# A change to a kernel

A Trainium2 kernel in Tile. Each change is traced through the code before it is run; then its result is given, and at the end why.

## The inputs

From the reference program:

~~~python
D_MODEL = 1024
BATCH = 1
SEQ = 512
DEPTH = 2
GRID_W = 64
NA_HEADS = 8
NA_HEAD_DIM = 64
NA_WIDTH = NA_HEADS * NA_HEAD_DIM
NA_ROWS = 8
NA_COLS = 16
Q_BLOCK_COLS = 16
KEY_BAND_COLS = Q_BLOCK_COLS + NA_COLS
N_COL_BLOCKS = GRID_W // Q_BLOCK_COLS
F_GROUPS = 4
F_GROUP_DIM = 128
F_WIDTH = F_GROUPS * F_GROUP_DIM
IN_COLS = 3 * NA_WIDTH + F_WIDTH + 2 * D_MODEL
D_FF = 2816
RMS_EPS = 1e-6
kernel_name = "hybrid_na_fnet_macaron_encoder"
_drawn_inputs = setup_inputs
def setup_inputs(seed: int = 0) -> dict:
    key = jax.random.key(seed)
    ks = jax.random.split(key, 20)
    L, D, F = DEPTH, D_MODEL, D_FF
    def w(k, shape, fan_in, mult=1.0):
        return jax.random.normal(k, shape, jnp.float32) * (mult * fan_in ** -0.5)
    def gain(k, shape):
        return 1.0 + 0.05 * jax.random.normal(k, shape, jnp.float32)
    return {
        "x": jax.random.normal(ks[0], (BATCH, SEQ, D), jnp.float32),
        "ffn1_norm": gain(ks[1], (L, D)),
        "ffn1_w_in": w(ks[2], (L, D, 2 * F), D),
        "ffn1_w_out": w(ks[3], (L, F, D), F),
        "mix_norm": gain(ks[4], (L, D)),
        "mix_w_in": w(ks[5], (L, D, IN_COLS), D),
        "mix_gate_bias": 0.1 * jax.random.normal(ks[6], (L, 2, D), jnp.float32),
        "na_rpb": 0.5 * jax.random.normal(ks[7], (L, NA_HEADS, 2 * NA_ROWS - 1, 2 * NA_COLS - 1), jnp.float32),
        "na_w_out": w(ks[8], (L, NA_WIDTH, D), NA_WIDTH),
        "f_w_out": w(ks[9], (L, F_WIDTH, D), F_WIDTH),
        "mix_w_o": w(ks[10], (L, D, D), D),
        "ffn2_norm": gain(ks[11], (L, D)),
        "ffn2_w_in": w(ks[12], (L, D, 2 * F), D),
        "ffn2_w_out": w(ks[13], (L, F, D), F),
        "final_norm": gain(ks[14], (D,)),
    }
def setup_inputs(seed=0):
    import zlib
    import numpy as np
    out = dict(_drawn_inputs(seed))
    spreads = {}
    factors = {'mix_gate_bias': 2.792}
    for name, (base, spread) in spreads.items():
        noise = np.random.default_rng([zlib.crc32(name.encode()), seed]).standard_normal(out[name].shape)
        drawn = base * np.exp(spread * noise) if base else spread * noise
        out[name] = __import__('jax').numpy.asarray(drawn.astype(out[name].dtype))
    for name, factor in factors.items():
        out[name] = (out[name] * factor).astype(out[name].dtype)
    return out
~~~

## The kernel

This version passes the check below. Parts that the changes do not touch are left out, as marked.

~~~python
from contextlib import ExitStack, nullcontext
import numpy as np
import concourse.bass as bass
import concourse.tile as tile
from concourse import mybir
from concourse._compat import with_exitstack
F32 = mybir.dt.float32
F32R = mybir.dt.float32r
BF16 = mybir.dt.bfloat16
I32 = mybir.dt.int32
AF = mybir.ActivationFunctionType
ALU = mybir.AluOpType
AX = mybir.AxisListType
P = 128
D = 1024
T = 512
L = 2
DT = D // P
TB = T // P
# ... lines 20 to 26 left out
AHEAD = 2
# ... lines 28 to 33 left out
def _granules():
    names, at = [], {}
    def put(*key):
        at[key] = len(names)
        names.append(key)
# ... lines 39 to 77 left out
):
    nc = tc.nc
    V, S, G, PE = nc.vector, nc.scalar, nc.gpsimd, nc.tensor
# ... lines 81 to 83 left out
    wp = ctx.enter_context(tc.tile_pool(name="wp", bufs=1))
    kp = ctx.enter_context(tc.tile_pool(name="kp", bufs=1))
    pp = ctx.enter_context(tc.tile_pool(name="pp", bufs=8, space=bass.MemoryType.PSUM))
# ... lines 87 to 91 left out
    def slot(dt=F32, s="k", shape=(4, 256)):
        return kp.tile([P, *shape], dt, tag="k", name=nm(s), bufs=23)
    def hilo(s):
        t = slot(F32R, s, (2, T))
        return t[:, 0, :], t[:, 1, :]
    def bank(s="ps"):
        return pp.tile([P, T], F32, tag="ps", name=nm(s))
    def pair(s="ps"):
        return [bank(s), bank(s)]
    x = cp.tile([P, TB, D], F32, tag="x", name="x")
# ... lines 102 to 106 left out
    warm = slot(BF16, "warm", (T,))
    V.memset(warm, 0.0)
    S.activation(warm[:, 0:1], ones, AF.Tanh)
# ... lines 110 to 112 left out
    class Raw:
        def __init__(self, key, n=1024, plus=None):
            self.key, self.n, self.plus, self.t = key, n, plus, None
        def load(self, parts=1):
            if self.t is None:
# ... lines 118 to 123 left out
    class Item:
# ... lines 125 to 135 left out
        def prep(self, nxt):
            n = self.raw.n
            hi = wp.tile([P, 1024], F32R, tag="whi", name=nm("whi"), bufs=3)[:, 0:n]
# ... lines 139 to 141 left out
            if self.neg:
                S.activation(hi, t, AF.Copy, scale=-1.0)
                self.last = V.scalar_tensor_tensor(lo, t, -1.0, hi.bitcast(F32), ALU.mult, ALU.subtract)
            else:
                for c in range(0, n, n // self.parts):
                    cs = slice(c, c + n // self.parts)
                    S.activation(hi[:, cs], t[:, cs], AF.Copy)
                    if nxt:
                        nxt.summed()
                    self.last = V.tensor_tensor(lo[:, cs], t[:, cs], hi[:, cs].bitcast(F32), ALU.subtract)
# ... lines 152 to 154 left out
    def stage_items():
        items, st = [], 0
        def add(*a, **k):
            items.append(Item(*a, stage=st, **k))
# ... lines 159 to 216 left out
    class Stream:
# ... lines 218 to 222 left out
        def fetch(self, to):
            n = len(self.items)
            while self.loaded < min(to, n) and self.items[self.loaded].stage <= self.stage:
                self.items[self.loaded].load()
                self.loaded += 1
        def prep(self, to):
            n = len(self.items)
            while self.prepped < min(to, n) and self.items[self.prepped].stage <= self.stage:
                self.fetch(self.prepped + self.depth)
                ahead = self.items[self.prepped + 1 : min(self.prepped + 2, self.loaded)]
                self.items[self.prepped].prep(ahead[0] if ahead else None)
# ... lines 234 to 239 left out
        def next(self, ahead=AHEAD):
            self.prep(self.pos + 1 + ahead)
            it = self.items[self.pos]
            self.pos += 1
            return it.out
    ws = Stream()
    raw_pool = [None]
    def mm3(ps, lh, ll, rh, rl, start, stop, again=False):
        PE.matmul(ps, lh, rh, start=start, stop=False, skip_group_check=again)
        PE.matmul(ps, lh, rl, start=False, stop=False, skip_group_check=again)
        PE.matmul(ps, ll, rh, start=False, stop=stop, skip_group_check=again)
    def split(hi, lo, src, scale=None):
        if scale is None:
            S.activation(hi, src, AF.Copy)
            V.tensor_tensor(lo, src, hi.bitcast(F32), ALU.subtract)
            return
        S.activation(hi, src, AF.Copy, scale=scale)
        V.scalar_tensor_tensor(lo, src, scale, hi.bitcast(F32), ALU.mult, ALU.subtract)
# ... lines 258 to 268 left out
    class Norm:
# ... lines 270 to 278 left out
        def squares(self, i, j, bs=(0, 1)):
            for tb in [2 * j + b for b in bs]:
                junk = sp.tile([P, T], BF16, tag="junk", name=nm("junk"), bufs=2)
                k = 4 * i + tb
                S.activation(junk, x[:, tb, i * T : (i + 1) * T], AF.Square, accum_out=self.ssq[:, k : k + 1])
        def tiles(self, i):
            if self.h[i] is None:
                self.h[i] = np_.tile([P, 4, T], F32R, tag="xh", name=nm("xh"), bufs=2)
                self.l[i] = np_.tile([P, 4, T], F32R, tag="xl", name=nm("xl"), bufs=2)
        def given(self, i, k, src):
            self.tiles(i)
            g = self.gain(4 * i + k)
            split(self.h[i][:, k, :], self.l[i][:, k, :], src, g)
            for j in range(2):
                if (i, j) not in self.raw:
                    self.raw[i, j] = slot(F32, "xr")
                V.tensor_scalar(self.raw[i, j][:, k, :], src[:, j * 256 : (j + 1) * 256], g, None, ALU.mult)
        def later(self, *quads):
            self.due += quads
        def settle(self):
            while self.due:
                self.quad(*self.due.pop(0))
        def quad(self, i, j):
            self.quad_high(i, j)()
        def quad_high(self, i, j):
# ... lines 304 to 306 left out
            raw = self.raw[i, j] = slot(F32, "xr")
            for k2 in range(2):
# ... lines 309 to 313 left out
                for k in range(2):
                    kt = 2 * k2 + k
                    S.activation(raw[:, kt, :], tr[:, k, :], AF.Copy, scale=self.gain(4 * i + kt))
            S.activation(hq, raw, AF.Copy)
            return lambda: V.tensor_tensor(lq, raw, hq.bitcast(F32), ALU.subtract)
# ... lines 319 to 321 left out
        def terms(self, tb):
            e, f = small("e", 1), small("ef", 1)
            V.tensor_scalar(e, self.ssq[:, tb : tb + 1], 1.0 / D, EPS, ALU.mult, ALU.add)
            V.tensor_scalar(f, e, -0.5, None, ALU.mult)
            return e, f
        def inverse(self, tb, e, f):
            b = self.ssq[:, 4 + tb : 5 + tb]
            q, mh, r, t = small("sq", 1), small("mh", 1), small("inv", 1), small("rt", 1)
            self.inv[tb] = r
            S.activation(q, b, AF.Sqrt, scale=1.0 / D, bias=e)
            yield
            V.tensor_scalar(mh, b, -0.5 / D, f, ALU.mult, ALU.add)
            V.reciprocal(r, q)
            yield
            V.tensor_scalar(t, r, r, mh, ALU.mult, ALU.mult)
            V.tensor_scalar(r, t, 1.5, r, ALU.add, ALU.mult)
            yield
        def inverses(self, a):
# ... lines 340 to 343 left out
            yield
            V.tensor_scalar(ms, ms, 1.0 / D, EPS, ALU.mult, ALU.add)
            S.activation(q, ms, AF.Sqrt)
            yield
            V.reciprocal(r, q)
            yield
            V.tensor_tensor(t, r, r, ALU.mult)
            yield
            V.scalar_tensor_tensor(t, t, -0.5, ms, ALU.mult, ALU.mult)
            yield
            V.scalar_tensor_tensor(r, t, 1.5, r, ALU.add, ALU.mult)
            yield
# ... lines 356 to 364 left out
        def rstd_steps(self):
# ... lines 366 to 369 left out
            S.activation(q, ms, AF.Sqrt)
            yield
# ... lines 372 to 375 left out
            yield
# ... lines 377 to 381 left out
        def spread(self, R):
# ... lines 383 to 385 left out
            src = bass.AP(tensor=row.tensor, offset=row.offset, ap=[[0, P], [1, T]])
            G.dma_start(out=R, in_=src)
    def late_low(parts, again=False):
        for ps, lh, ll, rh, _, start, _ in parts:
            PE.matmul(ps, lh, rh, start=start, stop=False, skip_group_check=again)
            PE.matmul(ps, ll, rh, start=False, stop=False, skip_group_check=again)
        for ps, lh, _, _, rl, _, stop in parts:
            PE.matmul(ps, lh, rl, start=False, stop=stop, skip_group_check=again)
    def product(ps, acts, kts, start, stop=True, again=False, hook=None, by_block=False, ahead=AHEAD):
        h, l, off = acts
        n = (len(kts) + 1) // 2
        def granule(i, w, b):
            res = []
            for k, kt in enumerate(kts[2 * i : 2 * i + 2]):
                c, z = slice(off + b * P, off + (b + 1) * P), slice(k * T, (k + 1) * T)
                res.append((
# ... lines 402 to 405 left out
        if by_block:
            w = [ws.next() for _ in range(n)]
# ... lines 408 to 411 left out
        for i in range(n):
            w = ws.next(AHEAD if i < n - 1 else ahead)
# ... lines 414 to 420 left out
    def product_T(ps, acts, start):
        h, l, off = acts
        c = slice(off, off + 256)
        wh, wl = ws.next()
        for part in range(2):
            for m in range(2):
                to = ps[:, m * 256 : (m + 1) * 256]
                for k in range(4):
                    z = slice(k * 256 + m * P, k * 256 + (m + 1) * P)
                    if part:
                        PE.matmul(to, wl[:, z], h[:, k, c], start=False, stop=k == 3, skip_group_check=True)
                    else:
                        one = start and m == 0 and k == 0
                        PE.matmul(to, wh[:, z], h[:, k, c], start=one, stop=False, skip_group_check=True)
                        PE.matmul(to, wh[:, z], l[:, k, c], start=False, stop=False, skip_group_check=True)
# ... lines 436 to 438 left out
    def parts(src, s):
        h, l = slot(F32R, s + "h"), slot(F32R, s + "l")
        split(h, l, src)
        return h, l, 0
    K4 = list(range(4))
    def snap(ps):
        t = slot(F32, "sn", (2, T))
        for b in range(2):
            S.activation(t[:, b, :], ps[b], AF.Copy)
        return t
    def less(ps, t):
        for b in range(2):
            res = V.tensor_tensor(t[:, b, :], ps[b], t[:, b, :], ALU.subtract)
        return res
    def combos(norm, t4):
# ... lines 454 to 459 left out
        def combine(m):
            p, a, b, op = {
                5: ((0, 0), (0, 0), (0, 1), ALU.subtract),
                7: ((0, 1), (0, 1), (1, 1), ALU.subtract),
                6: ((0, 0), (1, 1), (0, 0), ALU.add),
                4: ((1, 0), (1, 0), (0, 0), ALU.subtract),
            }[m]
            V.tensor_tensor(raw[p], raw[a], raw[b], op)
            yield
            if m != 4 or not t4:
                acts[m] = (slot(F32R, f"t{m}h"), slot(F32R, f"t{m}l"), 0)
            h, l, _ = acts[m]
            S.activation(h, raw[p], AF.Copy)
            yield
            V.tensor_tensor(l, raw[p], h.bitcast(F32), ALU.subtract)
            yield
        return acts, combine
    def stage_ffn(norm, nxt, late):
        hx, lx = norm.h, norm.l
        at = {}
        def at_tile(h, j, c):
            if (h, j, c) not in at:
                at[h, j, c] = slot(F32, "at")
            return at[h, j, c]
        def to_at(a, j, f0, n):
            for q in range(0, n, 2):
# ... lines 486 to 491 left out
                if places[1] == (h, c, i + 1):
                    S.activation(at_tile(h, j, c)[:, i : i + 2, :], tr, AF.Copy)
                else:
                    for k, (h, c, i) in enumerate(places):
                        S.activation(at_tile(h, j, c)[:, i, :], tr[:, k, :], AF.Copy)
# ... lines 497 to 500 left out
        def plain(kt, w, kk, js):
            wh, wl = w
            c = slice(kk * T, (kk + 1) * T)
            i, k = divmod(kt, 4)
            parts = []
            for j in js:
                for b in range(2):
                    t = slice((2 * j + b) * P, (2 * j + b + 1) * P)
                    parts.append((pcl[j][b], hx[i][:, k, t], lx[i][:, k, t], wh[:, c], wl[:, c], kt == 0, kt == DT - 1))
# ... lines 510 to 514 left out
        if first:
            for g in range(2):
                w = ws.next()
                for kk in range(2):
                    plain(2 * g + kk, w, kk, (0, 1))
            w2 = [ws.next(), ws.next()]
# ... lines 521 to 524 left out
            with tc.manual_schedule(engines={mybir.EngineType.DVE, mybir.EngineType.Activation}):
                b11, b12, b21, b22 = raw[0, 0], raw[0, 1], raw[1, 0], raw[1, 1]
                V.tensor_tensor(b11, b11, b12, ALU.subtract)
                V.tensor_tensor(b12, b12, b22, ALU.subtract)
# ... lines 529 to 533 left out
                V.tensor_tensor(b21, b21, b22, ALU.subtract)
                acts[6] = parts(b22, "t2")
                ws.prep(ws.pos + 3)
# ... lines 537 to 540 left out
        def plain_out():
            for j in range(2):
                th = slot(F32, "th", (2, 256))
                for b in range(2):
                    c = 2 * j + b
                    S.activation(th[:, b, :], pcl[j][b][:, 0:256], AF.Tanh, scale=norm.rh[:, c : c + 1])
# ... lines 547 to 551 left out
                late_at.append((th, j, 0, 2))
        def settle_at():
            while late_at:
                to_at(*late_at.pop(0))
        def gate(g, j):
            th = slot(F32, "th", (2, T))
            for b in range(2):
                c = 2 * j + b
                S.activation(th[:, b, :], g[:, b, :], AF.Tanh, scale=norm.rh[:, c : c + 1])
# ... lines 561 to 568 left out
        def hl(src, c, s):
            n = len(CHUNK[0][c])
            h, l = slot(F32R, s + "h"), slot(F32R, s + "l")
            split(h[:, 0:n, :], l[:, 0:n, :], src)
# ... lines 573 to 576 left out
        def update(ps, i, j, sign, bs=(0, 1)):
# ... lines 578 to 581 left out
        for c in range(3):
            steps.append((1, c, lambda c=c: part(0, 0, c)))
        for c in range(3):
            steps.append((2, c, lambda c=c: part(1, 0, c)))
        for c in range(3):
            steps.append((5, c, lambda c=c: comb(part(0, 0, c), part(0, 0, c), part(0, 1, c), ALU.subtract)))
            steps.append((6, c, lambda c=c: comb(part(0, 0, c), part(0, 0, c), part(1, 1, c), ALU.add)))
            steps.append((7, c, lambda c=c: comb(part(0, 1, c), part(0, 1, c), part(1, 1, c), ALU.subtract)))
            steps.append((3, c, lambda c=c: part(1, 1, c)))
        for c in range(3):
            steps.append((4, c, lambda c=c: comb(part(1, 0, c), part(1, 0, c), part(0, 0, c), ALU.subtract)))
# ... lines 593 to 610 left out
        def half_gate(g, j):
            r = R[:, j * 256 : (j + 1) * 256].unsqueeze(1).to_broadcast([P, 2, 256])
            th = slot(F32, "th", (2, 256))
            V.tensor_tensor(g, g, r, ALU.mult)
            S.activation(th, g, AF.Tanh, scale=0.5)
            V.scalar_tensor_tensor(g, th, 1.0, g, ALU.add, ALU.mult)
            return r
        def half_times(g, r, u, to, j):
            V.tensor_tensor(to, u, r, ALU.mult)
            V.tensor_tensor(at_tile(0, j, 0)[:, 0:2, :], g, to, ALU.mult)
        def first_block():
            f0 = 2
            def snap_T(ps):
                t = slot(F32, "sn", (2, 256))
                S.activation(t, ps.rearrange("p (m t) -> p m t", m=2), AF.Copy)
                return t
            def less_T(ps, t):
                V.tensor_tensor(t, ps.rearrange("p (m t) -> p m t", m=2), t, ALU.subtract)
# ... lines 629 to 632 left out
            if len(norm.due) == 2:
                norm.quad(*norm.due.pop(0))
# ... lines 635 to 639 left out
            sb = snap(pb)
# ... lines 641 to 660 left out
            less(pa, sb)
# ... lines 662 to 666 left out
            times(z2, [sb[:, 0, :], sb[:, 1, :]], 1)
# ... lines 668 to 675 left out
            late_at.extend([(z2, 1, f0, 4), (z1, 0, f0, 4)])
        if not first:
            R = slot(F32, "R", (2, T))[:, 0, :]
            first_block()
        for jb in range(0 if first else 1, NB):
            f0 = 2 + 4 * jb
            if first and jb == 0:
                with tc.manual_schedule(engines={mybir.EngineType.DVE, mybir.EngineType.Activation}):
# ... lines 684 to 692 left out
                    sb = snap(pb)
                    norm.rstd()
            else:
                pa, pb, s1, sb = two(jb)
# ... lines 697 to 706 left out
            less(pa, sb)
# ... lines 708 to 710 left out
            times(z2, [sb[:, 0, :], sb[:, 1, :]], 1)
# ... lines 712 to 717 left out
        if late or nxt.mix:
            tc.keep_in_program_order(S.activation(small("sq", 1), ones, AF.Sqrt))
        ps = {}
        for i, (m, c, _) in enumerate(steps):
# ... lines 722 to 727 left out
            if m == 4 and c == 0 and nxt.mix:
                make(i + 2)
                ws.finish_stage()
                swap_pools(1)
            product(
                ps[key], made.pop(i), list(range(len(CHUNK[0][c]))), c == 0 and m in (1, 2, 3, 5, 7), c == 2,
# ... lines 734 to 750 left out
            if m == 4 and c == 0 and late:
                gf[0] = slot(F32, "gf", (D,))
# ... lines 753 to 774 left out
            elif late:
                with (
                    tc.issue_after(ws.items[-1].last.ins),
                    tc.manual_schedule(engines={mybir.EngineType.DVE, mybir.EngineType.Activation}),
                ):
                    ready = nxt.inverses(2)
                    next(ready)
                    gained(2, 0)
                    next(ready)
# ... lines 784 to 786 left out
                    scaled(nxt, 2)
                    update(ps[7], 1, 0, 1, (0,))
                    nxt.squares(1, 0, (0,))
                    root = [nxt.inverse(b, *nxt.terms(b)) for b in range(2)]
                    next(root[0])
                    gained(3, 0)
                    gained(3, 1)
                    scaled(nxt, 3)
                    update(ps[7], 1, 0, 1, (1,))
                    nxt.squares(1, 0, (1,))
                    next(root[1])
                    next(root[0])
                    gained(0, 0)
                    next(root[0])
                    gained(0, 1)
                    scaled(nxt, 0)
                    next(root[1])
                    next(root[1])
# ... lines 805 to 813 left out
    def half(tb, i=None):
        c = slice(0, D) if i is None else slice(i * T, (i + 1) * T)
        return ob[tb][:, c], x[:, tb, c], gf[0][:, c], out[:, tb, c]
    def gained(tb, i):
        if tb not in ob:
            ob[tb] = slot(F32, "o", (D,))
        o_, v, g, _ = half(tb, i)
        V.tensor_tensor(o_, v, g, ALU.mult)
    def scaled(norm, tb):
        o_, _, _, to = half(tb)
        S.activation(o_, o_, AF.Copy, scale=norm.inv[tb])
        nc.sync.dma_start(out=to, in_=o_)
    def whole(norm, tb, i):
        if tb not in ob:
            ob[tb] = slot(F32, "o", (D,))
        o_, v, g, to = half(tb, i)
        V.scalar_tensor_tensor(o_, v, norm.inv[tb], g, ALU.mult, ALU.mult)
        nc.sync.dma_start(out=to, in_=o_)
    def stage_mixer(l, norm, nxt):
# ... lines 833 to 842 left out
        def constants():
            for _ in range(2):
                dfs.append(hilo("dft"))
            rt = slot(F32, "rot", (2, T))
            for hl in range(2):
                for c in range(2):
                    tc.keep_in_program_order(G.dma_start(out=dfs[c][hl], in_=dft[hl, c]))
                src = bass.AP(tensor=rot.tensor, offset=rot.offset + hl * T, ap=[[0, P], [1, T]])
                rots.append(rt[:, hl, :])
                tc.keep_in_program_order(G.dma_start(out=rots[hl], in_=src))
        def proj_T(scale, ahead=AHEAD):
            ps = bank()
            wh, wl = ws.next(ahead)
            for kt in range(DT):
                c = slice(kt * P, (kt + 1) * P)
                mm3(ps, wh[:, c], wl[:, c], *xs[kt], kt == 0, kt == DT - 1)
            def out():
                t = tmp(s="q")
                V.tensor_tensor(t, ps, R, ALU.mult)
                hi, lo = hilo("q")
                if scale is None:
                    S.activation(hi, t, AF.Copy)
                else:
                    S.activation(hi, t, AF.Copy, scale=scale)
                def rest():
                    if scale is None:
                        V.tensor_tensor(lo, t, hi.bitcast(F32), ALU.subtract)
                    else:
                        V.scalar_tensor_tensor(lo, t, scale, hi.bitcast(F32), ALU.mult, ALU.subtract)
# ... lines 872 to 877 stand in the diff
            steps = {m: combine(m) for m in (5, 6, 7, 4)}
            def step(m, n=1):
                for _ in range(n):
                    next(steps[m])
            step(5)
            def t1():
                step(5, 2)
                norm.squares(1, 0)
            pa = pair("A")
            product(pa, acts[1], K4, True, hook=t1)
            root = norm.rstd_steps()
            next(root)
            ws.items[ws.prepped + 1].summed()
            next(root)
            norm.spread(R)
            ws.prep(ws.pos + 3)
            low10 = norm.quad_high(*norm.due.pop(0))
            s1 = snap(pa)
            norm.low01()
            step(6, 2)
            pb = pair("B")
            product(pb, acts[5], K4, True, hook=low10)
            sb = snap(pb)
            S.activation(small("sq", 1), ones, AF.Exp)
            step(6)
            q0 = proj_T(DH**-0.5)
            step(7, 2)
# ... lines 905 to 909 left out
            step(4)
            pc = pair("C")
            product(pc, acts[2], K4, True)
            q[0] = q0()
            q1 = proj_T(DH**-0.5)
            k0 = k0()
            less(pc, s1)
            k[0] = k0()
            product(pb, acts[3], K4, False, again=True)
            q1 = q1()
            less(pb, s2)
            uh, ul = slot(F32R, "uh", (2, T)), slot(F32R, "ul", (2, T))
            S.activation(uh, s2, AF.Copy)
            q[1] = q1()
            norm.flip()
            product(pa, acts[7], K4, False, again=True, hook=lambda: V.tensor_tensor(ul, s2, uh.bitcast(F32), ALU.subtract))
            constants()
            S.activation(mir, mirror, AF.Copy)
            flipped = []
            for c in range(2):
                pm = bank()
                PE.matmul(pm, mir, uh[:, 1 - c, :], start=True, stop=False)
                PE.matmul(pm, mir, ul[:, 1 - c, :], start=False, stop=True)
                t = tmp(s="uf")
                S.activation(t, pm, AF.Copy, scale=norm.rflip[:, c : c + 1])
                flipped.append(t)
            less(pa, sb)
# ... lines 937 to 942 stand in the diff
                    hi, lo = hilo("u")
                    S.activation(hi, w, AF.Copy)
                    us[c].append((hi, lo))
                    rest.append((lo, w, hi))
# ... lines 947 to 955 stand in the diff
            for par in range(2):
                cs = slice(par * 256, (par + 1) * 256)
                for c in range(2):
                    uh, ul = u[c][par]
                    dh, dl = dfs[c]
                    mm3(ps[:, cs], uh[:, gs], ul[:, gs], dh[:, cs], dl[:, cs], c == 0, c == 1)
            return ps
        def rotated(ps, hook=None):
            m1, m2, b_ = tmp(s="m1"), tmp(s="m2"), tmp(s="bt")
            V.tensor_tensor(m1, ps, rots[0], ALU.mult)
            V.tensor_tensor(m2, ps, rots[1], ALU.mult)
            if hook:
                hook()
            V.tensor_tensor(b_[:, 0:256], m1[:, 0:256], m2[:, 256:512], ALU.add)
            V.tensor_tensor(b_[:, 256:512], m1[:, 256:512], m2[:, 0:256], ALU.subtract)
            return b_
        def high_of(t, s):
            hi, lo = hilo(s)
            S.activation(hi, t, AF.Copy)
            def low_of():
                V.tensor_tensor(lo, t, hi.bitcast(F32), ALU.subtract)
                return hi, lo
            return low_of
        def four_ch(b):
            bh, bl = b
            p1, p2 = bank(), bank()
            mm3(p1[:, 0:258], ch[:, 0, 0, :], ch[:, 0, 1, :], bh[:, 0:258], bl[:, 0:258], True, True)
            mm3(p2[:, 0:256], ch[:, 1, 0, :], ch[:, 1, 1, :], bh[:, 256:512], bl[:, 256:512], True, True)
            return p1, p2
        def four_q(p2):
            qs = tmp(s="fq")
            V.memset(qs[:, 0:1], 0.0)
            S.activation(qs[:, 1:256], p2[:, 1:256], AF.Copy)
            return qs
        def four_y(p1, qs):
            y = tmp(s="fy")
            V.tensor_tensor(y[:, 0:256], p1[:, 0:256], qs[:, 0:256], ALU.subtract)
# ... lines 993 to 995 left out
        def four_high(y):
            hi, lo = hilo("y")
            yv = y.rearrange("p (r b c) -> p b r c", r=8, b=8)
            hv = hi.rearrange("p (b r c) -> p b r c", b=8, r=8)
            S.activation(hv, yv, AF.Copy)
            def low_of():
                V.tensor_tensor(lo.rearrange("p (b r c) -> p b r c", b=8, r=8), yv, hv.bitcast(F32), ALU.subtract)
# ... lines 1003 to 1005 left out
        def bias_for(hp):
            bms[hp] = []
            for e in range(2):
                res = mp.tile([P, 3, 256], F32, tag="bm", name=nm("bm"), bufs=4)
                nc.sync.dma_start(out=res, in_=bias_in[(l * NH + 2 * hp + e)])
                bms[hp].append(res)
        def att_scores(i):
            hp, pr = divmod(i, 2)
            (qh, ql), (kh, kl) = q[hp], k[hp]
            ps = [bank(), bank()]
            for jj in range(2):
                j = 2 * pr + jj
                ks = slice(BAND[j] * 64, BAND[j] * 64 + 256)
                qs = slice(j * P, (j + 1) * P)
                for i, (a, b) in enumerate(((qh, kh), (qh, kl), (ql, kh))):
                    for e in range(2):
                        r = slice(64 * e, 64 * e + 64)
                        PE.matmul(
                            ps[e][:, jj * 256 : (jj + 1) * 256], a[r, qs], b[r, ks], start=i == 0, stop=i == 2
                        )
            return ps
        class Probs:
# ... lines 1028 to 1032 left out
            def maxes(self, e):
                hp, pr = divmod(self.i, 2)
                for jj in range(2):
                    c, z = slice(jj * 256, (jj + 1) * 256), 2 * e + jj
                    V.tensor_tensor_reduce(
                        self.s[e][:, c], self.ps[e][:, c], bms[hp][e][:, pr + jj, :], -1.0, -NEG, ALU.add, ALU.min,
                        self.nmx[:, z : z + 1],
                    )
            def exps(self, e):
                for jj in range(2):
                    c, z = slice(jj * 256, (jj + 1) * 256), 2 * e + jj
                    t = self.s[e][:, c]
                    S.activation(t, t, AF.Exp, scale=-1.0, bias=self.nmx[:, z : z + 1], accum_out=self.sm[:, z : z + 1])
            def inverse(self, e):
                V.reciprocal(self.rs[:, 2 * e : 2 * e + 2], self.sm[:, 2 * e : 2 * e + 2])
            def scaled(self, e):
                for jj in range(2):
                    c, z = slice(jj * 256, (jj + 1) * 256), 2 * e + jj
                    S.activation(self.s[e][:, c], self.s[e][:, c], AF.Copy, scale=self.rs[:, z : z + 1])
        def att_probs(i, ps):
            p_ = Probs(i, ps)
            for e in range(2):
                p_.maxes(e)
            for e in range(2):
                p_.exps(e)
                p_.inverse(e)
            for e in range(2):
                p_.scaled(e)
            return p_.s
        def transposed(s_):
            res = []
            for jj in range(2):
                pt = bank()
                for e in range(2):
                    for c in range(2):
                        PE.transpose(
                            pt[:, (2 * c + e) * P : (2 * c + e + 1) * P],
                            s_[e][:, jj * 256 + c * P : jj * 256 + (c + 1) * P], ident,
                        )
                res.append(pt)
            return res
        def att_trans(s_):
            res = []
            for pt in transposed(s_):
                hi, lo = hilo("p")
                with tc.high_priority():
# ... lines 1079 to 1085 stand in the diff
            for jj in range(2):
                ph, pl = p_[jj]
                for c in range(2):
# ... lines 1089 to 1094 stand in the diff
                r = slice(64 * e, 64 * e + 64)
                split(oh[r], ol[r], pv[r, :, e, :])
# ... lines 1097 to 1103 stand in the diff
                    pt_[i] = att_trans(sc.pop(i))
            if hp < 4:
                ps = [att_scores(i) for i in (2 * hp, 2 * hp + 1)]
                for i, p in zip((2 * hp, 2 * hp + 1), ps):
                    sc[i] = att_probs(i, p)
        def rows_of(src, tb, w, kts=range(4), ps=None):
            ps = bank() if ps is None else ps
            t = slice(tb * P, (tb + 1) * P)
            for kt in kts:
                h_, l_ = src[kt]
                wh, wl = w[kt // 2]
                c = slice((kt % 2) * T, (kt % 2 + 1) * T)
# ... lines 1116 to 1125 stand in the diff
                        two = [rows_of(src, b, w, (0, 1, 2)) for b in range(2)]
                ps = rows_of(src, tb, w, (3,), two[tb]) if ahead and tb < 2 else rows_of(src, tb, w)
                S.activation(to[i, tb // 2][:, tb % 2, :], ps, AF.Copy)
                yield
        def gate_block(i, bias, acts, after):
            r = norm.r
            def arg(src, which, j):
                t = src if src is not None else slot(F32, "ga", (2, T))
                for b in range(2):
                    c = 2 * j + b
                    V.scalar_tensor_tensor(
                        t[:, b, :], pa[b] if src is None else t[:, b, :], r[:, c : c + 1],
                        bias[which][:, i * T : (i + 1) * T], ALU.mult, ALU.add,
                    )
                S.activation(t, t, AF.Tanh, scale=0.5)
                return t
            def gated(t, y):
                V.scalar_tensor_tensor(y, t, 1.0, y, ALU.add, ALU.mult)
            done = []
            def both(j):
                if j in done and (i, j) in ns:
                    V.tensor_tensor(fs[i, j], fs[i, j], ns[i, j], ALU.add)
                done.append(j)
            def with_f(t, j):
                gated(t, fs[i, j])
                both(j)
            def with_n(t, j):
# ... lines 1153 to 1158 left out
            for m in ORDER:
# ... lines 1160 to 1163 left out
                elif m == 5:
                    pb = pair("B")
                    product(pb, acts[5], K4, True)
                    sb = snap(pb)
# ... lines 1168 to 1176 left out
                elif m == 7:
                    product(pa, acts[7], K4, False, again=True)
                    less(pa, sb)
                    with_f(arg(sb, 1, 1), 1)
                elif m == 3:
                    product(pb, acts[3], K4, False, again=True)
                    less(pb, s2)
                    with_n(arg(s2, 0, 1), 1)
                else:
                    product(pa, acts[4], K4, False, again=True)
                    with_f(arg(None, 1, 0), 0)
                if m in after:
                    after[m]()
            return ga if (i, 0) not in ns else [fs[i, 0], fs[i, 1]]
        def merge(i, ga, w, j):
            for b in range(2):
                ps = rows_of(o, 2 * j + b, w)
                g = ga[j][:, b, :]
                V.scalar_tensor_tensor(g, g, 1.0, ps, ALU.add, ALU.mult)
            V.tensor_tensor(ga[j], ga[j], fs[i, j], ALU.add)
        mq = {}
        def to_channels(i, ga, j):
            mq[i, j] = slot(F32, "mq")
            for q in range(2):
                tr = bank("tr").rearrange("p (a b) -> p a b", a=2)
                for k in range(2):
                    for b in range(2):
                        d = (2 * q + k) * P
                        PE.transpose(tr[:, k, b * P : (b + 1) * P], ga[j][:, b, d : d + P], ident)
# ... lines 1206 to 1245 stand in the diff
                p0.maxes(0)
                p0.maxes(1)
                p0.exps(0)
                p1.maxes(0)
                p0.inverse(0)
                p0.exps(1)
                p1.maxes(1)
                p0.inverse(1)
# ... lines 1254 to 1261 stand in the diff
                    nc.sync.dma_start(out=t[0:64].bitcast(F32), in_=vt[s][64:128].bitcast(F32))
                    nc.sync.dma_start(out=t[64:128].bitcast(F32), in_=vt[s + 1][0:64].bitcast(F32))
                    vs.append(t)
                bias_for(1)
                f0, f1 = four_ch(b_[0]), four_ch(b_[1])
                g0, g1 = four_q(f0[1]), four_q(f1[1])
                k2 = k2()
                y0 = four_y(f0[0], g0)
                p1.exps(0)
                p1.exps(1)
                y1 = four_y(f1[0], g1)
                y0 = four_high(y0)
                y1 = four_high(y1)
                fp = [four_pos(2), four_pos(3)]
                def inverses():
                    p1.inverse(0)
                    p1.inverse(1)
                bt = [rotated(fp[0], inverses)]
                p1.scaled(0)
                p1.scaled(1)
                q3 = proj_T(DH**-0.5, 0)
                bh = [high_of(bt[0], "b")]
                bt.append(rotated(fp[1]))
                ts = transposed(p0.s) + transposed(p1.s)
                bh.append(high_of(bt[1], "b"))
                q3 = q3()
                ws.prep(ws.pos + 1)
                ph = [high_of(t, "p") for t in ts]
                ph = [h() for h in ph]
                pt_ = {0: ph[0:2], 1: ph[2:4]}
                p2, p3 = [Probs(i, att_scores(i)) for i in (2, 3)]
                k3 = proj_T(None, 1)
                p2.maxes(0)
                p2.maxes(1)
                p2.exps(0)
                p2.exps(1)
                b_ = [bh[0]()]
                p3.maxes(0)
                p2.inverse(0)
                p2.inverse(1)
                p3.maxes(1)
                b_.append(bh[1]())
                p2.scaled(0)
                p2.scaled(1)
                yf += [y0(), y1()]
                f0, f1 = four_ch(b_[0]), four_ch(b_[1])
                g0, g1 = four_q(f0[1]), four_q(f1[1])
                k3 = k3()
                y0 = four_y(f0[0], g0)
# ... lines 1311 to 1333 stand in the diff
        f_some(1)
        B = {(i, j): [z[i].bitcast(F32)[:, :, j * 256 : (j + 1) * 256] for z in (hx, lx)] for i in range(2) for j in range(2)}
        def minus(p, q, s):
            t = [slot(F32, s), slot(F32, s)]
            for z in range(2):
                V.tensor_tensor(t[z], p[z], q[z], ALU.subtract)
                yield t
            V.tensor_tensor(t[0], t[0], t[1], ALU.add)
            yield t
        att_next(3)
        f_some(2)
        att_outs(2)
        f_some(1)
        first = minus(B[0, 0], B[0, 1], "t1")
        next(first)
        att_next(4)
        swap_pools(0)
        next(first)
        f_some(1)
        att_outs(3)
        t12, _ = next(first)
        ws.prep(ws.pos + 2)
        bias = []
        for which in range(2):
            b_ = slot(F32, "gb", (D,))
            src = bass.AP(tensor=gbias.tensor, offset=gbias.offset + (2 * l + which) * D, ap=[[0, P], [1, D]])
            nc.sync.dma_start(out=b_, in_=src)
            bias.append(b_)
        acts = {1: (hx[0], lx[0], 0), 2: (hx[1], lx[1], 0), 3: (hx[1], lx[1], 256), 4: (hx[0], lx[0], 256)}
        def high(src, s):
            h = slot(F32R, s + "h")
            S.activation(h, src, AF.Copy)
            return h
        def low(h, src, s):
            l_ = slot(F32R, s + "l")
            V.tensor_tensor(l_, src, h.bitcast(F32), ALU.subtract)
            return h, l_, 0
        with tc.manual_schedule(engines={mybir.EngineType.DVE, mybir.EngineType.Activation}):
            h1 = high(t12, "t1")
            ws.prep(ws.pos + 3)
            third = minus(B[0, 1], B[1, 1], "t3")
            next(third)
# ... lines 1376 to 1379 left out
            next(third)
            acts[6] = low(h2, t12, "t2")
            w = [ws.next(), ws.next()]
        for _ in fill(o, ns, 0, w):
            pass
        def behind_weights():
            return tc.issue_after(ws.items[ws.prepped - 1].last.ins)
        def third_parts():
            with behind_weights():
                t3, _ = next(third)
                h3 = high(t3, "t3")
                acts[7] = low(h3, t3, "t3")
        def fourth():
            with behind_weights():
                V.tensor_tensor(t12, B[1, 0][0], t12, ALU.subtract)
# ... lines 1395 to 1400 left out
        a5 = combo(m00, m00, m01, ALU.subtract, "m5")
        w = [ws.next(), ws.next()]
        merge(1, ga1, w, 1)
        merge(1, ga1, w, 0)
        pa = pair("wA")
        product(pa, a1, K4, True, hook=lambda: to_channels(1, ga1, 1))
# ... lines 1407 to 1415 left out
        V.tensor_tensor(m01, m01, m11, ALU.subtract)
# ... lines 1417 to 1420 left out
        with tc.manual_schedule(engines={mybir.EngineType.PE}):
            with tc.manual_schedule(engines={mybir.EngineType.DVE}):
                put(pc, 0, 0, 1, (0,))
                product(pa, a6, K4, False, again=True, ahead=1)
# ... lines 1425 to 1427 left out
                a4 = combo(m10, m10, m00, ALU.subtract, "m4")
# ... lines 1429 to 1435 left out
        product(pa, a4, K4, False, again=True, hook=lambda: nxt.quad(0, 1))
# ... lines 1437 to 1439 left out
    def put(ps, i, j, sign, bs=(0, 1)):
# ... lines 1441 to 1447 left out
    def mix_raw(n):
        return slot(F32, "raw", (1024,))
    scope_pool = [None]
    def swap_pools(kind, fetch=True):
# ... lines 1452 to 1461 left out
        if fetch:
            ws.enter(ws.stage + 1)
    S.dma_start(out=gn, in_=gains)
    swap_pools(0, False)
    norm = Norm(0)
    with tc.manual_schedule(engines={mybir.EngineType.SP}):
        for kts in ((0,), (1,), (2, 3), (4, 5), (6, 7)):
            src = slot(F32, "xt", (2, T))[:, 0 : len(kts), :]
            nc.sync.dma_start(out=src, in_=xtr[:, kts[0] : kts[-1] + 1, :])
            ws.fetch(kts[-1] // 2 + 1)
            for k, kt in enumerate(kts):
                norm.given(*divmod(kt, 4), src[:, k, :])
        ws.fetch(6)
        for tb in range(TB):
            nc.sync.dma_start(out=x[:, tb, :], in_=xin[:, tb, :])
        nc.sync.dma_start(out=idents, in_=ident_in)
        ws.fetch(10)
# ... lines 1479 to 1481 left out
        norm, nxt = nxt, Norm(3 * l + 2)
        stage_mixer(l, norm, nxt)
        norm, nxt = nxt, Norm(3 * l + 3)
        stage_ffn(norm, nxt, l == L - 1)
        norm = nxt
# ... lines 1487 to 1495 left out
def _weights(g):
    wst = np.zeros((len(GRAN), P, 1024), np.float32)
    for l in range(L):
        for w in (1, 2):
# ... lines 1500 to 1510 left out
            for j in range(NB):
                c0 = 256 + T * j
                for i in range(2):
                    k1, k2 = (2 * i, 2 * i + 1), (4 + 2 * i, 5 + 2 * i)
                    for q, m, k in (("a", gate, k1), ("b", gate, k2), ("c", up, k1), ("d", up, k2)):
# ... lines 1516 to 1527 left out
        def four(name, i, w1, c1, w2, c2):
            for z in range(2):
                k1, k2 = (2 * z, 2 * z + 1), (4 + 2 * z, 5 + 2 * z)
                for q, m, c, k in (("a", w1, c1, k1), ("b", w1, c1, k2), ("c", w2, c2, k1), ("d", w2, c2, k2)):
# ... lines 1532 to 1576 left out
def kernel(**inputs):
    import concourse.bacc as _bacc
    from concourse.bass_utils import run_bass_kernel_spmd as _run
# ... lines 1580 to 1582 left out
    xin = np.ascontiguousarray(xp.reshape(TB, P, D).transpose(1, 0, 2))
# ... lines 1584 to 1597 left out
    o = nc.dram_tensor("out_0_dram", (P, TB, D), F32, kind="ExternalOutput").ap()
# ... lines 1599 to 1604 left out
~~~

## The check

Each version is built for the chip and then run in the instruction-level simulator with its race detector on. The run must end, and the outputs must be finite and agree with the reference within bounds. A version can fail by a data race, a semaphore race, a deadlock, NaN or inf, wrong values, a read of memory that it has not written, or a refusal by the build. The simulator fills memory that was never written with NaN and refuses most reads of bytes that still belong to an earlier tile. Tile gives a tile its slot at its first write; tiles of one tag take their slots in the order in which the code first writes them, while other ready work may be reordered; a deadlock over slots is found when the kernel is built.

## Change 1, to the kernel above

~~~diff
--- before.py
+++ after.py
@@ -872,6 +872,14 @@
                     return hi, lo
                 return rest
             return out
+        vt = [None] * TB
+        def v_high(b, src):
+            vt[b] = slot(F32R, "v", (2, T))
+            S.activation(vt[b][:, 0, :], src, AF.Copy, scale=norm.r[:, b : b + 1])
+        def v_low(b, src):
+            V.scalar_tensor_tensor(
+                vt[b][:, 1, :], src, norm.r[:, b : b + 1], vt[b][:, 0, :].bitcast(F32), ALU.mult, ALU.subtract
+            )
         def proj_UV():
             acts, combine = combos(norm, None)
             ws.depth = 8
@@ -937,6 +945,8 @@
             k1 = proj_T(None)
             us, rest = [[], []], []
             for c in range(2):
+                v_high(2 + c, sb[:, c, :])
+            for c in range(2):
                 for op in (ALU.add, ALU.subtract):
                     w = tmp(s="ue")
                     V.scalar_tensor_tensor(w, s1[:, c, :], norm.r[:, c : c + 1], flipped[c], ALU.mult, op)
@@ -947,9 +957,11 @@
                     if len(rest) > 1:
                         l_, w_, h_ = rest.pop(0)
                         V.tensor_tensor(l_, w_, h_.bitcast(F32), ALU.subtract)
+            for c in range(2):
+                v_low(2 + c, sb[:, c, :])
             product(pa, acts[4], K4, False, again=True)
             ws.depth = FETCH
-            return us, rest[0], k1, [pa[0], pa[1], sb[:, 0, :], sb[:, 1, :]]
+            return us, rest[0], k1, [pa[0], pa[1]]
         def four_pos(g):
             ps = bank()
             gs = slice(g * P, (g + 1) * P)
@@ -1079,7 +1091,7 @@
                     split(hi, lo, pt)
                 res.append((hi, lo))
             return res
-        def att_out(i, p_):
+        def att_pv(i, p_):
             hp, pr = divmod(i, 2)
             po = bank()
             hs = slice(hp * P, (hp + 1) * P)
@@ -1089,6 +1101,9 @@
                     vh, vl = vch[BAND[2 * pr + jj] + 2 * c]
                     cs = slice(c * 256, (c + 1) * 256)
                     mm3(po[:, jj * 256 : jj * 256 + 256], vh[:, hs], vl[:, hs], ph[:, cs], pl[:, cs], c == 0, c == 1)
+            return po
+        def att_split(i, po):
+            hp, pr = divmod(i, 2)
             pv = po.rearrange("p (a e q) -> p a e q", a=2, e=2)
             oh, ol = [z[:, pr * 256 : pr * 256 + 256].rearrange("p (a q) -> p a q", a=2) for z in o[hp]]
             for e in range(2):
@@ -1097,7 +1112,7 @@
         def att_outs(hp):
             o.append(hilo("o"))
             for i in (2 * hp, 2 * hp + 1):
-                att_out(i, pt_.pop(i))
+                att_split(i, att_pv(i, pt_.pop(i)))
         def att_next(hp):
             if hp:
                 for i in (2 * hp - 2, 2 * hp - 1):
@@ -1116,10 +1131,10 @@
                 mm3(ps, h_[:, t], l_[:, t], wh[:, c], wl[:, c], kt == 0, kt == 3)
             return ps
         fs, ns = {}, {}
-        def fill(src, to, i, w=None):
-            ahead = w is not None
+        def fill(src, to, i, w=None, tbs=range(TB)):
+            ahead = src is o
             w = w or [ws.next(), ws.next()]
-            for tb in range(TB):
+            for tb in tbs:
                 if tb % 2 == 0:
                     to[i, tb // 2] = slot(F32, "fs", (2, T))
                     if ahead and tb == 0:
@@ -1206,40 +1221,38 @@
                 S.activation(mq[i, j][:, 2 * q : 2 * q + 2, :], tr, AF.Copy)
         yf = []
         def f_rows():
-            for i in range(2):
-                yield from fill(yf, fs, i)
+            yield from fill(yf, fs, 0, first_f, range(1, TB))
+            yield from fill(yf, fs, 1)
+        def f_mm():
+            first_f.extend([ws.next(1), ws.next(1)])
+            ps = rows_of(yf, 0, first_f)
+            def copied():
+                fs[0, 0] = slot(F32, "fs", (2, T))
+                S.activation(fs[0, 0][:, 0, :], ps, AF.Copy)
+            return copied
+        first_f = []
         f_fill = f_rows()
         def f_some(n):
             for _ in range(n):
                 next(f_fill)
-        vt = [None] * 4
         with tc.manual_schedule(engines={mybir.EngineType.DVE, mybir.EngineType.Activation}):
             u, (ul_, uw, uh_), k1, vsrc = proj_UV()
-            def v_high(b):
-                vt[b] = slot(F32R, "v", (2, T))
-                S.activation(vt[b][:, 0, :], vsrc[b], AF.Copy, scale=norm.r[:, b : b + 1])
-            def v_low(b):
-                V.scalar_tensor_tensor(
-                    vt[b][:, 1, :], vsrc[b], norm.r[:, b : b + 1], vt[b][:, 0, :].bitcast(F32), ALU.mult, ALU.subtract
-                )
             with tc.manual_schedule(engines={mybir.EngineType.PE}):
                 V.tensor_tensor(ul_, uw, uh_.bitcast(F32), ALU.subtract)
                 fp = [four_pos(0), four_pos(1)]
                 bias_for(0)
-                v_high(0)
-                v_high(1)
+                v_high(0, vsrc[0])
+                v_high(1, vsrc[1])
                 k1 = k1()
                 bt = [rotated(fp[0])]
-                v_high(2)
-                v_high(3)
                 bh = [high_of(bt[0], "b")]
                 bt.append(rotated(fp[1]))
                 bh.append(high_of(bt[1], "b"))
                 k[1] = k1()
                 b_ = [bh[0](), bh[1]()]
                 q2 = proj_T(DH**-0.5)
-                v_low(0)
-                v_low(1)
+                v_low(0, vsrc[0])
+                v_low(1, vsrc[1])
                 p0, p1 = [Probs(i, att_scores(i)) for i in range(2)]
                 q2 = q2()
                 k2 = proj_T(None, 1)
@@ -1254,8 +1267,6 @@
                 p0.scaled(0)
                 p0.scaled(1)
                 q[2] = q2()
-                v_low(2)
-                v_low(3)
                 vs = []
                 for s in range(3):
                     t = slot(F32R, "vs", (2, T))
@@ -1311,23 +1322,32 @@
                 p3.exps(0)
                 y1 = four_y(f1[0], g1)
                 y0 = four_high(y0)
+                p3.inverse(0)
                 yf.append(y0())
+                p3.exps(1)
                 y1 = four_high(y1)
-                p3.exps(1)
+                p3.inverse(1)
                 yf.append(y1())
+                p3.scaled(0)
+                p3.scaled(1)
                 k[2] = k2()
                 q[3] = q3()
-                p3.inverse(0)
-                p3.inverse(1)
-                p3.scaled(0)
-                p3.scaled(1)
                 k[3] = k3()
-                sc = {2: p2.s, 3: p3.s}
                 vch = {i: (t[:, 0, :], t[:, 1, :]) for i, t in ((0, vt[0]), (1, vs[0]), (2, vt[1]), (3, vs[1]), (4, vt[2]), (5, vs[2]), (6, vt[3]))}
-        bias_for(2)
-        att_outs(0)
-        f_some(1)
-        att_next(2)
+                bias_for(2)
+                o.append(hilo("o"))
+                po = [att_pv(i, pt_.pop(i)) for i in range(2)]
+                f_row = f_mm()
+                att_split(0, po[0])
+                ts = transposed(p2.s) + transposed(p3.s)
+                ph = [high_of(t, "p") for t in ts[0:2]]
+                pt_[2] = [h() for h in ph]
+                att_split(1, po[1])
+                ph = [high_of(t, "p") for t in ts[2:4]]
+                pt_[3] = [h() for h in ph]
+                f_row()
+                ps = [att_scores(i) for i in (4, 5)]
+        sc = {i: att_probs(i, z) for i, z in zip((4, 5), ps)}
         bias_for(3)
         f_some(2)
         att_outs(1)
~~~

### Trace

1. Hunks in order.
 - `vt`, `v_high`, `v_low` move above `proj_UV` and take `src`; tag "k" slots.
 - Inside `proj_UV`, `v_high(2/3)` comes before the four "u" slots and `v_low(2/3)` before the m=4 product. The returned list shrinks to the two `pa` banks.
 - `att_out` splits into `att_pv` (one bank) and `att_split` (into `o[hp]`).
 - `fill` gains `tbs`, and `ahead` becomes `src is o`.
 - `f_rows` starts at tb 1; `f_mm` computes tb 0 with `ws.next(1)` twice.
 - The four late V calls leave the scheduled block.
 - `p3.inverse/scaled` move ahead of `k2()`.
 - `bias_for(2)`, the first outputs, the transposes of pairs 2 and 3 and the scores of pairs 4 and 5 enter the block. `att_outs(0)`, `f_some(1)` and `att_next(2)` go.

2. V values. Old `vsrc[2]` and `vsrc[3]` were `sb[:, 0, :]` and `sb[:, 1, :]`. New c=0 passes `sb[:, 0, :]` with `norm.r` column 2; c=1 passes `sb[:, 1, :]` with column 3. `less(pa, sb)` stands before both, and nothing printed writes `sb` afterwards. Is `norm.r` ready? The neighbouring `V.scalar_tensor_tensor(w, s1..., norm.r[:, c : c + 1]...)` reads it at the same place, but for columns 0 and 1; the writer of columns 2 and 3 is in left-out lines. Since `q0()` already needs `R`, spread from the token inverses, all four blocks' inverses have been issued. Tile orders the reader behind the writer.

3. Operands. `v_low(2)` reads two full-partition SBUF tiles that start at partition 0, so the quadrant hang of the Trainium skill's VectorE page has no case. `v_low(0)` reads one PSUM input (`pa[0]`) and one SBUF input, as before. `vt[b][:, 0, :]` is written by ACT in `v_high` before DVE reads it, for each b. Different engines, so a Tile semaphore joins them.

4. Slots of tag "k" around "u". ACT and DVE are in program order here, so a tile whose release stands later on those queues could close a cycle. A count of those visible: q0, q1, k0 (3), `dfs` (2), `rt` (1), s1, sb (2), acts[4] (2), v (2), u (4) = 16. Prefetched raw weights add to this. If `depth` is 8 and all raws are in this tag, about 7 remain after the last prep, giving 23 against 23. Does that deadlock?

5. Testing step 4. `k1 = proj_T(None)` calls `prep(pos + 3)`: k1 and both m=4 granules are prepared. PE is not under a manual schedule there, so the m=4 matmuls need only `pa` (free after `less`) and prepared weights, and can release acts[4] with no later ACT work. The unreleasable count is then 21. The same counting applied to the old code at the second `high_of(..., "b")` gives: q/k 4, dfs 2, rt 1, sb 1, u 4, v 4, b 2 = 18, plus about 6 raws = 24. That code builds with 23, so this counting overstates by at least 1. The new u point is then about 20, or 22 with acts[4]. At the b point the new code is one lower than the old, as `sb` is already released. No cycle is shown; the exact raw count is in left-out lines.

6. Generators. Old yields: 4 + 4 = 8; calls 1+2+1+2+1+1 = 8. New yields: 3 + 4 = 7, calls 2+1+2+1+1 = 7. No StopIteration. `fill(yf, fs, 0, first_f, range(1, TB))` is evaluated at the first `next`, after `first_f.extend`, so `w or [...]` keeps the two granules. For tb=1, `tb % 2` is 1, so `to[0, 0]` must exist: `copied()` made it and wrote half 0. tb=1 writes half 1, tb=2 makes `fs[0, 1]`, tb=3 fills it.

7. `ahead = src is o`. For `yf` it is False, although w is given; so `two` is never read there. The printed `fill(o, ns, 0, w)` still has it True.

8. `f_mm` inputs. `rows_of(yf, 0, first_f)` uses kt 0..3; `yf += [y0(), y1()]` then two appends give four entries before it. Weights: k3 used ahead 1, so k3 and w0 are prepared. First `next(1)` prepares w1, second w2. Three `whi` buffers: w2 takes k3's, whose matmuls are earlier on PE. With the default AHEAD, w3 would have needed w0's buffer inside the ordered block; the argument 1 avoids that.

9. PSUM banks. `att_pv` twice: 2. `f_mm`: 1. `transposed` of two pairs: 4. Total 7 of 8. Earlier ones (`f0`, `f1`, `k3`, p3 scores) have their readers earlier on ACT/DVE: `four_q`, `four_y`, `k3`, `maxes`. Then four score banks: one is free, the others come from `att_split(0)`, `high_of`, and so on, all printed before and needing only earlier PE work. The score readers `att_probs` come outside the block. No cycle.

10. Can PE start `transposed(p2.s)`? `p2.scaled` and now `p3.scaled` are earlier on ACT; `p3.inverse(0)` follows `exps(0)`, and `inverse(1)` follows `exps(1)`. `scaled` follows both. Correct.

11. "k" slots late: v and vs 7, q2 q3 k2 k3 4, yf 4, o 1, p hilos of pairs 2 and 3 4, fs 1 = 21. The four p hilos of pairs 0 and 1 are read by `att_pv`, before the transposes on PE, so they free in time. The old order reached the same 21 at `att_next(2)`.

12. Handover. `pt_[2]` and `pt_[3]` are set before `att_outs(1)`; each list holds the jj=0 and jj=1 pairs, as `ts` has two banks per pair. `sc` now holds 4 and 5, which `att_next(3)` pops. `o[0]` is appended before `att_split(0)`, and `att_outs(1)` appends `o[1]`. `vch` is bound before `att_pv`. `q[2]`, `k[2]` are bound before `att_scores(4)`.

13. `bias_for(2)` takes the two `bm` buffers of pair 0 (4 in all), read by the p0 and p1 maxes earlier; it is traced before `att_probs` reads `bms[2]`. `bias_for(3)` takes those of pair 1, read by the p2 and p3 maxes.

14. Weighing: values, counts and names are consistent. The riskiest new access is the V slot write ahead of the "u" slots, under deadlock pressure. The early release of `sb` by `v_low(2 + c, ...)` and the m=4 granules already prepared by `k1 = proj_T(None)` ease it. Forecast: it should pass, with a residual chance of a slot deadlock.

Verdict before the run: it passes the check (chance of passing: 82 in 100).

### Result

The version passed the check.

## Why change 1 passed

A near version deadlocked:

~~~text
DeadlockException: Deadlock detected!
Tile whi_775_3960 (needed by I-3962, InstActivation from kernel.py::148) is waiting for a slot of tag 'whi' of pool 'wp' (bufs=3); all of that tag's slots are held by whi_752_3818, whi_771_3952, whi_773_3956.
Tile ps_788_4020 (needed by I-4022, InstMatmult from kernel.py::1035) is waiting for a slot of tag 'ps' of pool 'pp' (bufs=8); all of that tag's slots are held by ps_769_3926, ps_770_3939, ps_777_3964, ps_778_3981, ps_779_3986, ps_780_3991, ps_781_3996, ps_787_4019.
If the tiles on a line above must be live at the same time, raise bufs= for their tag or give some of them another tag.
  line 1619, in kernel: with tile.TileContext(nc) as tc:
~~~

From that version to this one:

~~~diff
--- before.py
+++ after.py
@@ -1225,5 +1225,5 @@
             yield from fill(yf, fs, 1)
         def f_mm():
-            first_f.extend([ws.next(), ws.next()])
+            first_f.extend([ws.next(1), ws.next(1)])
             ps = rows_of(yf, 0, first_f)
             def copied():
~~~

The easiest place to break is `f_mm`, inside the block where ACT, DVE and PE keep program order. `k3 = proj_T(None, 1)` leaves k3's weights and w0 prepared. `ws.next(1)` calls `prep(pos + 2)`, so the two calls add w1 and w2. The third `whi` buffer is the one that k3's earlier matmuls release.

With `ws.next()` the two calls prepare up to w3. w0 and w1 are read again by tb 1 to 3 in `f_rows`, after the block. The message fits: `whi_775_3960` (w3) waits while `whi_752_3818`, `whi_771_3952` and `whi_773_3956` (likely w0, w1, w2) hold all 3. Its ACT copy stands ahead of the ACT copies in `att_split`, `high_of` and `f_row()`.

Those copies would release `ps` banks. The eight held are likely the two `po` (769, 770), the `f_mm` row (777), four transposes (778 to 781) and the first score bank (787). The second score bank, 788, cannot be had. The later PE matmuls that would release w0 stand behind the scores, which closes the cycle.

The deciding rule comes from code and message: in an ordered block, a prefetch must not need a buffer whose last reader stands after the block, if that reader waits, directly or through other work, for something that stands behind the prefetch in the block's order. The build found it, so no program reaches a chip.

The trace in hindsight. The forecast was right. Step 8 decided it: it counted w0, w1 and w2 in three `whi` buffers and said that the default AHEAD would need w0's buffer for w3. Step 9's 7 of 8 banks agrees with the held list, whose eighth is the first score bank.

One remark in step 1 is false: the four late V calls do not leave the scheduled block. They leave only the inner block that orders PE, since `proj_UV` is called inside the outer block that keeps ACT and DVE in program order, as step 4 itself says. The forecast did not rest on that remark. 

Steps 4 and 5 rest on a guess at the prefetched raw tiles and on left-out lines; step 2 rests on an unseen writer of `norm.r` columns 2 and 3. The pass settles that the 23 "k" slots suffice and that `norm.r` is ready in the simulator. A chip was not run.

To carry over. When matmuls that keep their weights for later rows move into a block of fixed engine order, count the weight tiles that each `ws.next` prepares against the `whi` buffers. Check that each reused buffer's last reader stands earlier in that block, or at least waits for nothing that stands behind the prefetch there.
